# A change to a kernel

A Trainium2 kernel in Tile. Each change is traced through the code before it is run; then its result is given, and at the end why.

## The inputs

From the reference program:

~~~python
D_MODEL = 1024
BATCH = 1
SEQ = 512
DEPTH = 2
DEC_BATCH = 8
DEC_SEQ = 8
PAST_LEN = 4096
PAGE_SIZE = 128
N_MIXERS = 2
EXPAND = 2
D_INNER = EXPAND * D_MODEL
HEAD_DIM = 64
N_HEADS = D_INNER // HEAD_DIM
W_LORA = 96
A_LORA = 96
V_LORA = 64
POOL_WINDOWS = (2, 4, 8, 16)
N_POOL_GROUPS = len(POOL_WINDOWS)
POOL_GROUP = D_INNER // N_POOL_GROUPS
POOL_BUF = max(POOL_WINDOWS) - 1
N_RWKV = (DEPTH + 1) // 2
N_POOL = DEPTH // 2
NORM_EPS = 1e-6
GN_EPS = 64e-5
kernel_name = 'rwkv7_pool_hybrid_step'
_drawn_inputs = setup_inputs
def setup_inputs(seed: int = 0) -> dict:
    key = jax.random.key(seed)
    ks = iter(jax.random.split(key, 64))
    f32 = jnp.float32
    def nrm(shape, s):
        return jax.random.normal(next(ks), shape, f32) * s
    def uni(shape, lo, hi):
        return jax.random.uniform(next(ks), shape, f32, lo, hi)
    D, C, NR, NP = D_MODEL, D_INNER, N_RWKV, N_POOL
    NV = max(NR - 1, 0)
    return {
        'x_prompt': nrm((BATCH, SEQ, D), 1.0),
        'x_sample': nrm((DEC_BATCH, DEC_SEQ, D), 1.0),
        'state_shift': nrm((NR, DEC_BATCH, D), 1.0),
        'state_wkv': nrm((NR, DEC_BATCH, N_HEADS, HEAD_DIM, HEAD_DIM), 0.5),
        'state_pool': nrm((NP, DEC_BATCH, POOL_BUF, C), 1.0),
        'rwkv_norm': 1.0 + nrm((NR, D), 0.05),
        'rwkv_mu': uni((NR, 6, D), 0.0, 1.0),
        'rwkv_w_r': nrm((NR, D, C), D ** -0.5),
        'rwkv_w_k': nrm((NR, D, C), D ** -0.5),
        'rwkv_w_v': nrm((NR, D, C), D ** -0.5),
        'rwkv_w_z': nrm((NR, D, C), D ** -0.5),
        'rwkv_w0': uni((NR, C), -6.0, -1.0),
        'rwkv_w1': nrm((NR, D, W_LORA), D ** -0.5),
        'rwkv_w2': nrm((NR, W_LORA, C), 0.3 * W_LORA ** -0.5),
        'rwkv_a0': nrm((NR, C), 0.1),
        'rwkv_a1': nrm((NR, D, A_LORA), D ** -0.5),
        'rwkv_a2': nrm((NR, A_LORA, C), 0.5 * A_LORA ** -0.5),
        'rwkv_v0': nrm((NV, C), 0.1),
        'rwkv_v1': nrm((NV, D, V_LORA), D ** -0.5),
        'rwkv_v2': nrm((NV, V_LORA, C), 0.5 * V_LORA ** -0.5),
        'rwkv_k_k': 0.85 + nrm((NR, C), 0.05),
        'rwkv_k_a': 1.0 + nrm((NR, C), 0.05),
        'rwkv_r_k': nrm((NR, N_HEADS, HEAD_DIM), 0.1),
        'rwkv_gn_g': 1.0 + nrm((NR, C), 0.05),
        'rwkv_gn_b': nrm((NR, C), 0.02),
        'rwkv_w_o': nrm((NR, C, D), C ** -0.5),
        'pool_norm': 1.0 + nrm((NP, D), 0.05),
        'pool_w_in': nrm((NP, D, 2 * C), D ** -0.5),
        'pool_w_grp': nrm((NP, N_POOL_GROUPS, POOL_GROUP, POOL_GROUP), POOL_GROUP ** -0.5),
        'pool_b_grp': nrm((NP, N_POOL_GROUPS, POOL_GROUP), 0.02),
        'pool_scale': 1.0 + nrm((NP, C), 0.1),
        'pool_w_o': nrm((NP, C, D), C ** -0.5),
        'final_norm': 1.0 + nrm((D,), 0.05),
    }
def setup_inputs(seed=0):
    import zlib
    import numpy as np
    out = dict(_drawn_inputs(seed))
    spreads = {}
    factors = {'rwkv_w1': 4.3, 'rwkv_w2': 4.225, 'rwkv_gn_b': 6.145, 'pool_b_grp': 5.791}
    for name, (base, spread) in spreads.items():
        noise = np.random.default_rng([zlib.crc32(name.encode()), seed]).standard_normal(out[name].shape)
        drawn = base * np.exp(spread * noise) if base else spread * noise
        out[name] = __import__('jax').numpy.asarray(drawn.astype(out[name].dtype))
    for name, factor in factors.items():
        out[name] = (out[name] * factor).astype(out[name].dtype)
    return out
~~~

## The kernel

This version passes the check below. Parts that the changes do not touch are left out, as marked.

~~~python
import numpy as np
import concourse.bass as bass
import concourse.tile as tile
from concourse import mybir
F32 = mybir.dt.float32
F32R = mybir.dt.float32r
I32 = mybir.dt.int32
AF = mybir.ActivationFunctionType
ALU = mybir.AluOpType
PSUM = bass.MemoryType.PSUM
DRAM = bass.MemoryType.DRAM
ET = mybir.EngineType
AX = mybir.AxisListType.X
T = 576
TP = 512
HT = 288
KD = 8
KC = 16
# ... lines 19 to 46 left out
    same = s[:, None] // 8 == t[None, :] // 8
# ... lines 48 to 154 left out
        "618.4 574.7 325.4 381.7 652.8 847.5 "
    ),
}
# ... lines 158 to 163 stand in the diff
    def __getitem__(self, k):
        return self.get()[k]
class Plan:
    ENG = ["PE", "ACT", "DVE", "POOL", "SP", "NIL"]
    LAT = {"PE": {"PE": 0, "ACT": 197, "DVE": 196, "POOL": 224, "SP": 0}, "ACT": {"PE": 230, "ACT": 38, "DVE": 131, "POOL": 159, "SP": 0},
           "DVE": {"PE": 202, "ACT": 128, "DVE": 127, "POOL": 155, "SP": 0}, "POOL": {"PE": 150, "ACT": 75, "DVE": 75, "POOL": 102, "SP": 0},
# ... lines 170 to 173 left out
        self.bufs, self.ops, self.users = {}, [], {}
# ... lines 175 to 177 left out
    def op(self, eng, dur, fn, need=(), use=(), due=0.0, dense=0, work=(0.0, 0.0)):
# ... lines 179 to 181 left out
        if dense in (1, 2):
            work = (dur - 6.0, work[1] or 864.0)
        self.ops.append((eng, float(dur), fn, sorted(set(need)), list(use), float(due), dense, work, label, self.ctx[1]))
        return i
    def order(self):
        ops, bufs = self.ops, self.bufs
        due = [o[5] for o in ops]
# ... lines 189 to 203 left out
        tick, work, warm = 0, 0.0, True
        cand = {e: [] for e in self.ENG}
        taken = {b: [] for b in bufs}
        held, done = {}, {}
# ... lines 208 to 212 left out
        while any(cand.values()):
            best = None
            for e in self.ENG:
                lo, pick = 1e17, []
                for i in cand[e]:
# ... lines 218 to 226 stand in the diff
                        pick.append((t, i))
                        lo = min(lo, t)
                if not pick:
                    continue
                d = share + RATE * (lo - free[e]) > -1
                t, i = min(((t, i) for t, i in pick if t <= lo),
                           key=lambda x: (ops[x[1]][6] < 3, (ops[x[1]][6] > 0) != d if e == "PE" else 0, due[x[1]], x[1]))
# ... lines 234 to 243 left out
            if e == "PE":
                k = int(t // self.TICK)
                if k != tick:
                    warm = k == tick + 1 and work >= self.WARM
                    tick, work = k, 0.0
# ... lines 249 to 281 left out
def body(tc, nc, a):
    V, S, G, PE, SP = nc.vector, nc.scalar, nc.gpsimd, nc.tensor, nc.sync
    stack = []
    def pool(name, bufs=1, space=None):
# ... lines 286 to 301 left out
    ident, bones, ones = C("ident"), C("bones"), C("ones")
# ... lines 303 to 309 left out
      SP.dma_start(out=cst, in_=a["cst"][:, :CO["xinit"][0]])
      SP.dma_start(out=par, in_=a["par"])
      V.tensor_scalar(out=dcols(0), in0=pcols("w0"), scalar1=0.5, scalar2=None, op0=ALU.mult)
      V.tensor_scalar(out=dcols(1), in0=pcols("a0"), scalar1=0.5, scalar2=None, op0=ALU.mult)
      V.tensor_scalar(out=dcols(2), in0=pcols("kk"), scalar1=0.5, scalar2=None, op0=ALU.mult)
      V.tensor_scalar(out=dcols(3), in0=pcols("kk"), scalar1=-1.0, scalar2=None, op0=ALU.mult)
      V.tensor_scalar(out=dcols(4), in0=pcols("ka"), scalar1=0.5, scalar2=None, op0=ALU.mult)
      V.tensor_scalar(out=dcols(5), in0=pcols("ka"), scalar1=-0.5, scalar2=1.0, op0=ALU.mult, op1=ALU.add)
      V.tensor_tensor(out=dcols(6), in0=pcols("bgrp"), in1=pcols("scale"), op=ALU.mult)
# ... lines 319 to 322 left out
    def split(src, hi, lo, hi_eng=None, lo_eng=None):
        (hi_eng or S).copy(out=hi, in_=src) if (hi_eng or S) is S else hi_eng.tensor_copy(hi, src)
        (lo_eng or V).tensor_tensor(out=lo, in0=src, in1=hi.bitcast(F32), op=ALU.subtract)
    def load_w(src, lo_eng=None, nm="w", pool=None):
        wf = wp.tile([128, 8, 128], F32, tag="wf", name="wf_" + nm)
        SP.dma_start(out=wf, in_=src)
# ... lines 329 to 333 left out
        PE.matmul(out, wh, xh, start=first, stop=False)
        PE.matmul(out, wh, xl, start=False, stop=False)
        PE.matmul(out, wl, xh, start=False, stop=last)
# ... lines 337 to 349 left out
        V.tensor_scalar(out=x, in0=x, scalar1=mul, scalar2=eps, op0=ALU.mult, op1=ALU.add)
        V.tensor_scalar(out=t.bitcast(I32), in0=x.bitcast(I32), scalar1=1, scalar2=None, op0=ALU.logical_shift_right)
        V.tensor_tensor(out=y.bitcast(I32), in0=magic[:, :9], in1=t.bitcast(I32), op=ALU.subtract)
# ... lines 353 to 360 left out
    a_d = [dp.tile([128, T], F32, name=f"a_d{i}") for i in range(KC)]
    p_d = [dp.tile([128, T], F32, name=f"p_d{i}") for i in range(KC)]
    r_d = [dp.tile([128, T], F32, name=f"r_d{i}") for i in range(KC)]
# ... lines 364 to 369 left out
        def op(eng, dur, fn, need=(), use=(), due=0.0, dense=0, work=(0.0, 0.0)):
# ... lines 371 to 373 left out
        def buf(n, *i):
            w = T if n in BUFT and n not in ("sg", "L") else None
            return bf(n, *i)[:, :w] if w else bf(n, *i)
        def dma(dur, out, in_, need=(), use=(), due=0.0):
            def f():
                SP.dma_start(out=out(), in_=in_())
# ... lines 380 to 387 left out
            def f(k=k):
                S.activation(buf("mx", "sq", k), xn[k], AF.Square)
            e = op("ACT", 573, f, [lx[k]], [("mx", "sq", k)], -100)
            for h in range(2):
                def f(k=k, h=h):
                    PE.matmul(buf("s", "ssq", h)[:, :HT], ones, hs(buf("mx", "sq", k), h), start=k == 0, stop=k == KD - 1)
                mms.append(op("PE", 480, f, [e] + mms[-2:-1], [("mx", "sq", k), ("s", "ssq", h)], -100, 2, (0, 1152)))
        rse, urs = [], ("L", "rs")
        rs = lambda: buf(*urs)[:, :T]
        for h in range(2):
            def f(h=h):
                S.activation(hs(rs(), h), buf("s", "ssq", h)[:, :HT], AF.Sqrt, bias=eps_c, scale=1.0 / 1024.0)
            e = op("ACT", 384, f, mms, [("s", "ssq", h), urs], -100)
            def f(h=h):
                V.reciprocal(hs(rs(), h), hs(rs(), h))
# ... lines 403 to 408 left out
            def f(k=k):
                V.scalar_tensor_tensor(out=xn[k], in0=xn[k], scalar=P_("norm", k), in1=rs(), op0=ALU.mult, op1=ALU.mult)
            e = op("DVE", 729, f, rse + mms[2 * k:2 * k + 2], [urs], d)
            E, eng, cc = (V, "DVE", 0.55) if k in DXV else (G, "POOL", 1.0)
            def f(k=k, E=E):
                E.tensor_tensor(out=dx[k][:, 1:TP], in0=xn[k][:, 0:TP - 1], in1=xn[k][:, 1:TP], op=ALU.subtract)
# ... lines 415 to 427 left out
        def mix(i, k, hi, lo, need, use, due, lo_eng, tag="mx"):
            um = (tag, i, k)
            def f():
                V.scalar_tensor_tensor(out=buf(*um), in0=dx[k], scalar=P_("mu", 8 * i + k), in1=xn[k], op0=ALU.mult, op1=ALU.add)
# ... lines 432 to 434 left out
            def f():
                S.copy(out=hi(), in_=buf(*um))
            e = op("ACT", 573, f, [e], [um] + use, due + .5)
            def f():
                (V if lo_eng == "DVE" else G).tensor_tensor(out=lo(), in0=buf(*um), in1=hi().bitcast(F32), op=ALU.subtract)
# ... lines 440 to 442 left out
        def proj(key, inst, ws, wk, xs, xe, tag, nm, due, rows=128):
# ... lines 444 to 458 left out
        for i, nm, wk, oh, ol, due in ((1, "w1", "WZ", th_h, th_l, -60.0), (4, "a1", "WO", xa_h, xa_l, -60.0 + 2)):
# ... lines 460 to 465 left out
                def f(h=h, nm=nm):
                    S.activation(hs(buf("td", nm)[:96], h), buf("s", nm, h)[:96, :HT], AF.Tanh if nm == "w1" else AF.Copy)
                e.append(op("ACT", 291, f, mm, [("td", nm), ("s", nm, h)], due + 9))
            def f(oh=oh, nm=nm):
                S.copy(out=oh, in_=buf("td", nm)[:96])
            x = op("ACT", 573, f, e, [("td", nm)], due + 9)
            def f(oh=oh, ol=ol, nm=nm):
                V.tensor_tensor(out=ol, in0=buf("td", nm)[:96], in1=oh.bitcast(F32), op=ALU.subtract)
# ... lines 474 to 492 left out
                def f(m=m, h=h):
                    S.copy(out=hs(buf("ks", m), h), in_=buf("kv", "k", m, h)[:, :HT])
                ke.append(op("ACT", 291, f, [kmm[h]], [uks, ("kv", "k", m, h)], dk + 6))
            def f(m=m):
                S.activation(buf("kq", m), buf("ks", m), AF.Square, scale=P_("kk", m))
# ... lines 498 to 503 left out
                def f(m=m, h=h):
                    S.copy(out=hs(buf("vs", m), h), in_=buf("kv", "v", m, h)[:, :HT])
                ve.append(op("ACT", 291, f, [vmm[h]], [uvs, ("kv", "v", m, h)], d0 + 6))
            dma(819, lambda m=m: v_d[m], lambda m=m: buf("vs", m), ve, [uvs], d0 + 12)
            def f(m=m):
                V.transpose(buf("vt", m).rearrange("p b c i -> p c b i"), buf("vs", m).rearrange("p (c b j) -> p c b j", b=2, j=32))
# ... lines 510 to 514 left out
            def f(m=m):
                S.copy(out=buf("lh", m), in_=buf("lf", m))
            e = op("ACT", 307, f, [ld], [ulf, ulh], d0 - 4)
            def f(m=m):
                G.tensor_tensor(out=buf("ll", m), in0=buf("lf", m), in1=buf("lh", m).bitcast(F32), op=ALU.subtract)
# ... lines 520 to 530 left out
                    def f(h=h, ps=ps, ut=ut, bias=bias):
                        S.activation(hs(buf(*ut), h), buf(*ps)[:, :HT], AF.Tanh, bias=bias, scale=0.5)
# ... lines 533 to 536 left out
                def f(m=m, h=h, ps=ps):
                    PE.matmul(buf(*ps)[:, :HT], bones, hs(buf("kq", m), h), start=True, stop=True)
                e = op("PE", 480, f, [kqe], [ukq, ps], d0 + 4, 2, (0, 1152))
                smm.append(e)
                def f(m=m, h=h, ps=ps):
                    V.tensor_scalar(out=hs(buf("kq", m), h), in0=buf(*ps)[:, :HT], scalar1=1e-24, scalar2=None, op0=ALU.max)
                e2.append(op("DVE", 365, f, [e], [ukq, ps], d0 + 5))
            def f(m=m):
                V.reciprocal(buf("kq", m), buf("kq", m))
            e = op("DVE", 3669, f, e2, [ukq], d0 + 8)
            def f(m=m):
                V.scalar_tensor_tensor(out=buf("kq", m), in0=buf("ks", m), scalar=D_(2, m), in1=buf("kq", m), op0=ALU.mult, op1=ALU.mult)
# ... lines 549 to 555 left out
            def f(m=m):
                V.tensor_tensor_scan(out=buf("L", m), data0=scan, data1=buf("sg", m), initial=0.0, op0=ALU.mult, op1=ALU.add)
# ... lines 558 to 566 left out
            def f(m=m):
                S.activation(buf("kh", m), buf("ta", m), AF.Identity, bias=D_(5, m), scale=D_(4, m))
            e = op("ACT", 760, f, pre["a1"], [uta, ukh], d0 + 4)
            def f(m=m):
                G.tensor_tensor(out=buf("kh", m), in0=buf("ks", m), in1=buf("kh", m), op=ALU.mult)
            khe = op("POOL", 1360, f, [e] + ke, [uks, ukh], d0 + 5)
            dma(819, lambda m=m: kh_d[m], lambda m=m: buf("kh", m), [khe], [ukh], d0 + 16)
            def f(m=m):
                V.scalar_tensor_tensor(out=buf("ta", m), in0=buf("ta", m), scalar=1.0, in1=buf("kq", m), op0=ALU.add, op1=ALU.mult)
            tae = op("DVE", 669, f, [rec, e], [uta, ukq], d0 + 10)
            def f(m=m):
                V.scalar_tensor_tensor(out=buf("Pp", m), in0=buf("ks", m), scalar=D_(3, m), in1=buf("Pp", m), op0=ALU.mult, op1=ALU.mult)
# ... lines 579 to 582 left out
                def f(m=m, j=j, u=u):
                    V.tensor_tensor(out=buf("BK", m)[:, :, j, :], in0=c9(buf(*u)), in1=c9(buf("Pi", m)), op=ALU.mult)
# ... lines 585 to 595 left out
                def f(m=m, k=k):
                    V.transpose(buf("BT", m)[:, k].rearrange("p b i c -> p c b i"), buf("BS", m)[:, k].rearrange("p (c b j) -> p c b j", b=2, j=32))
# ... lines 598 to 612 left out
                def f(m=m, h=h):
                    S.activation(hs(buf("ks", "z", m), h), buf("kv", "z", m, h)[:, :HT], AF.Silu)
# ... lines 615 to 621 left out
    pa = pool("pa", 1)
# ... lines 623 to 638 left out
    WZ, WO = (tuple([wf] + [wlp.tile([128, 8, 128], F32R, name=f"w{x}_{n}") for x in "hl"]) for n in "zo")
    SETS = {"WZ": WZ, "WO": WO}
    WBUF = {**{s + x: (0, 1) for s in SETS for x in "01"}, "Wf": (0, 1)}
    def buffers(BUF, sb, ps, f32r=lambda n, i: False):
        live = {}
# ... lines 644 to 653 left out
    def weights(op, src, key, inst, due, need=(), lo="DVE", nc_=128):
        wf, wh, wl = (t[:, :, :nc_] for t in SETS[key])
        def f():
            SP.dma_start(out=wf, in_=src)
# ... lines 658 to 661 left out
            def f(sl=sl):
                S.copy(out=wh[:, sl], in_=wf[:, sl])
            e = op("ACT", 520, f, need=[ld], use=[("Wf", key, *inst), (key + str(j), *inst)], due=due)
            def f(sl=sl):
                (V if lo == "DVE" else G).tensor_tensor(out=wl[:, sl], in0=wf[:, sl], in1=wh[:, sl].bitcast(F32), op=ALU.subtract)
            out.append([op(lo, 602 if lo == "DVE" else 1200, f, need=[e], use=[("Wf", key, *inst), (key + str(j), *inst)], due=due + 1)])
        return out
    TT = [128, EXT]
    BUFT = ("ks", "kq", "vs", "td", "Pc", "Pp", "Pi", "ta", "kh", "mx")
    BUF = {**{n: (TT, b) for n, b in (("ks", 2), ("kq", 2), ("vs", 1), ("td", 1), ("sg", 1), ("L", 1), ("Pc", 2), ("Pp", 1),
# ... lines 672 to 676 left out
    plan = Plan()
    plan.nc = nc
# ... lines 679 to 683 left out
    TIb = []
    tail = {}
    def swap_psum():
        psA_cm.__exit__(None, None, None)
        tail["psL"] = tc.tile_pool(name="psL", bufs=1, space=PSUM)
        tail["ps"] = tail["psL"].__enter__()
    def swap_sbuf():
        close()
# ... lines 692 to 714 stand in the diff
           "TI": (0, NTI), "rd": (0, 3), **WBUF}
    LATE, _o = {}, 0
    for n, shape in (("ACC", [KD, T]), ("um", [2, 8, 64]), ("SS", [8, 64]), ("yc", [9, 64]), ("sq", [9, 64]), ("v", [T]), ("zl", [T]), ("zs", [T])):
# ... lines 718 to 728 left out
    def buf(n, *i):
        return late(n) if n in LATE else buf_l(n, *i)
    def v2(t):
        return t.rearrange("p (h i) -> p h i", h=2)
    plan.bufs.update({**{n: b for n, (_, b) in BUF.items()}, **{n: 1 for n in LATE}})
    def op(eng, dur, fn, need=(), use=(), **kw):
        need = list(need)
# ... lines 736 to 746 left out
    by = {}
    rlast = []
    def rproj(m):
        plan.at("r", m)
        due = 7.0 * m + P0 - 40
# ... lines 752 to 764 left out
        for dst, src, u in ((rt, p_d, uP), (kh, kh_d, uK), (vs, v_d, uV)):
            def f(dst=dst, src=src):
                SP.dma_start(out=dst(), in_=src[m])
            ld.append(op("SP", 819, f, use=[u], due=due))
        e1, e4 = [], []
        for h in range(2):
            pk, bk = ("oo", "r", m, h), ("oo", "b", m, h)
            mms = []
            for k in range(KD):
# ... lines 774 to 777 left out
                mms.append(op("PE", 367, f, need=ws[k // 4] + [xre[k]] + mms[-1:], use=[pk, (f"{wn}{k // 4}", "r", m)], due=due + .1 * (8 * h + k),
                              dense=2))
            rlast.append(mms[-1])
            def f(h=h, pk=pk):
                V.tensor_tensor(out=hs(rt(), h), in0=buf(*pk)[:, :HT], in1=hs(rt(), h), op=ALU.mult)
            e1.append(op("DVE", 369, f, need=mms + ld[:1], use=[pk, uP], due=due + 4))
            def f(h=h, pk=pk):
                V.scalar_tensor_tensor(out=hs(kh(), h), in0=buf(*pk)[:, :HT], scalar=P_("rk", m), in1=hs(kh(), h), op0=ALU.mult,
                                       op1=ALU.mult)
            e = op("DVE", 369, f, need=mms + ld[1:2], use=[pk, uK], due=due + 4)
            def f(h=h, bk=bk):
                PE.matmul(buf(*bk)[:, :HT], bones, hs(kh(), h), start=True, stop=True)
            e = op("PE", 490, f, need=[e], use=[bk, uK], due=due + 5, dense=2, work=(0, 1152))
            def f(h=h, bk=bk):
                V.tensor_tensor(out=hs(vs(), h), in0=buf(*bk)[:, :HT], in1=hs(vs(), h), op=ALU.mult)
            e = op("DVE", 369, f, need=[e, ld[2]], use=[bk, uV], due=due + 6)
            def f(h=h):
                S.activation(hs(vs(), h), hs(vs(), h), AF.Identity, bias=P_("gnb", m))
            e4.append(op("ACT", 427, f, need=[e], use=[uV], due=due + 6))
        def f():
            SP.dma_start(out=r_d[m], in_=rt())
        by["r", m] = op("SP", 819, f, need=e1, use=[uP], due=due + 4)
# ... lines 800 to 835 stand in the diff
                    dab = buf("AB", m)[r0:r0 + 64, :, c0:c0 + n, :].rearrange("p h c t -> p c h t")
                    sab = pt_[0:64, 0:n, ac].rearrange("p c (h t) -> p c h t", h=2)
                    if c0 < 8:
                        S.copy(out=dab, in_=sab)
# ... lines 840 to 845 left out
                def f(c0=c0, n=n, q=q, pk=pk, rc=rc, mi=mi):
                    pt_ = buf(*pk).rearrange("p (a b) -> p a b", b=128)
                    V.tensor_tensor(out=buf("W3", m)[:, q, c0:c0 + n, :], in0=pt_[:, 0:n, rc],
                                    in1=mi.unsqueeze(1).broadcast_to([128, n, 64]), op=ALU.mult)
# ... lines 850 to 857 stand in the diff
                evs += [e1, e2]
        by["A", m], by["A8", m] = evs, [am[8, 0], am[8, 1]]
        due += 12
        rdm, xdm = rd[m % 3], xd[m % 3]
# ... lines 862 to 869 left out
            def f(r=r):
                SP.dma_start(out=buf("R", m)[36 * r:36 * r + 36], in_=rdm)
            rr.append(op("SP", 410, f, need=wr, use=[("R", m), ("rd", m)], due=due + 1))
        E, eng, cost = (V, "DVE", 0.5) if m == 0 else (G, "POOL", 1.0)
        def f():
            SP.dma_start(out=buf("X", m).rearrange("p q t -> p (q t)"), in_=a["cst"][0:108, CO["xinit"][0]:CO["xinit"][1]])
# ... lines 876 to 889 left out
        for r in range(3):
            def f(r=r):
                n = len(range(r, 32, 3))
                SP.dma_start(out=xdm[r:32:3].rearrange("q b t -> b q t"), in_=buf("X", m)[36 * r:36 * r + 36, :n])
            xw.append(op("SP", 282, f, need=[x], use=[("X", m), ("rd", m)], due=due))
        TI = Later(lambda: TIb[m % NTI])
        ti = []
# ... lines 897 to 908 stand in the diff
            def f(h=h):
                zm = buf(*pk)
                for c in range(4 * h, 4 * h + 4):
                    for r0 in (0, 64):
                        PE.matmul(zm[r0 + 32:r0 + 64, 32 * c:32 * c + 32], buf("AB", m)[r0:r0 + 32, 1, c, :],
                                  buf("T1", m)[r0:r0 + 32, c, :], start=True, stop=True)
            z1.append(op("PE", 245, f, need=[t1], use=[("AB", m), ("T1", m), pk, ("ZM", m)], due=due + 1, work=(180, 119)))
        z2 = []
        for r0 in (32, 96):
            def f(r0=r0):
                S.copy(out=buf("ZM", m)[r0:r0 + 32].rearrange("p c t -> p (c t)"), in_=buf(*pk)[r0:r0 + 32, 0:256])
            z2.append(op("ACT", 264, f, need=z1, use=[pk, ("ZM", m)], due=due + 2))
        z3 = []
        for h in range(2):
            def f(h=h):
                x12 = buf(*px_)
# ... lines 925 to 936 stand in the diff
        plan.at("c", m)
        due = P0 + (m - 1) * PER + 8
        TI = Later(lambda: TIb[m % NTI])
        uRA, uUV, uSV, uBKT, uPc, uSS, uTI = (("RA", m), ("UV", m), ("SV", m), ("BKT", m), ("Pc", m), ("SS", m), ("TI", m))
        def f():
            SP.dma_start(out=buf("Pc", m), in_=p_d[m])
# ... lines 943 to 946 left out
        def f():
            SP.dma_start(out=fl(buf("UV", m)[64:128]), in_=vrows)
        lUV = op("SP", 819, f, need=rw, use=[uUV], due=due + 2)
        def f():
            SP.dma_start(out=fl(buf("SV", m)[64:128, 0:2]), in_=vrows[:, 0:2])
        lSV = [op("SP", 410, f, use=[uSV], due=due)]
# ... lines 953 to 958 stand in the diff
        def f():
            SP.dma_start(out=buf("SS", m), in_=a["swkv"][m])
        lSS = op("SP", 728, f, use=[uSS], due=due + 10)
        idn = []
        for q in range(2):
            def f(q=q):
                r0 = 64 * q
                S.copy(out=buf("SV", m)[r0:r0 + 64, 2 * q:2 * q + 2, 8, :], in_=v2(ident[r0:r0 + 64, r0:r0 + 64]))
            idn.append(op("ACT", 147, f, need=lSV, use=[uSV], due=due + 10))
        due = P0 + m * PER
# ... lines 969 to 1003 stand in the diff
        for c in range(8):
            d = due + 3 * c
# ... lines 1006 to 1020 stand in the diff
                        V.tensor_copy(o, v2(dsp))
                    else:
                        V.scalar_tensor_tensor(out=o, in0=SV[r0:r0 + 64, 2 * q:2 * q + 2, c, :],
                                               scalar=buf("Pc", m)[r0:r0 + 64, 64 * c + 63:64 * c + 64], in1=v2(dsp),
                                               op0=ALU.mult, op1=ALU.add)
                SVe[c + 1].append(op("DVE", 131 if c == 0 else 196, f, need=[mm, lPc],
                                     use=[ck, uSV, uPc] + ([("FS", m)] if c == 7 else []), due=d, dense=3))
        def f():
# ... lines 1029 to 1052 stand in the diff
                def f(q=q, b=b):
                    S.activation(v2(buf("um", m)[:, q, b, :]), buf("UV", m)[:, 2 * q:2 * q + 2, 8, :], AF.Copy,
                                 scale=C("seq")[:, b:b + 1])
                msk.append(op("ACT", 240, f, need=UVe[8], use=[uUV, ("um", m)], due=due + 12))
        def f():
            G.tensor_tensor(out=buf("SS", m), in0=buf("SS", m),
# ... lines 1059 to 1070 stand in the diff
        def f():
# ... lines 1072 to 1091 stand in the diff
        due = P0 + (m + 1) * PER
        sk, yk, uyc, usq, usm = ("sx", m), ("yy", m), ("yc", m), ("sq", m, 0), ("sm", m)
        ys = by["y", m]
# ... lines 1095 to 1110 stand in the diff
            V.tensor_tensor(out=buf("yc", m)[:, 0:8], in0=buf(*yk).rearrange("p (c i) -> p c i", i=64),
                            in1=sm(1)[:, 0:8].unsqueeze(2).broadcast_to([128, 8, 64]), op=ALU.subtract)
        c9 = dve(602, f, [mn], [usm, yk, uyc], due)
        def f():
            S.activation(buf("sq", m, 0), buf("yc", m), AF.Square)
        sq = op("ACT", 573, f, need=[c8, c9], use=[uyc, usq], due=due + 1)
        def f():
            V.tensor_reduce(out=sm(2), in_=buf("sq", m, 0), op=ALU.add, axis=AX)
        x = dve(669, f, [sq], [usq, usm], due + 2)
        def f():
            V.tensor_scalar(out=sm(2), in0=sm(2), scalar1=1.0 / 64.0, scalar2=GN_EPS, op0=ALU.mult, op1=ALU.add)
# ... lines 1122 to 1126 left out
        def f():
            V.tensor_tensor(out=sm(3).bitcast(I32), in0=magic[:, :9], in1=sm(0).bitcast(I32), op=ALU.subtract)
        x = dve(78, f, [x], [usm], due + 3)
        for _ in range(3):
            def f():
                V.tensor_tensor(out=sm(0), in0=sm(3), in1=sm(3), op=ALU.mult)
            x = dve(78, f, [x], [usm], due + 3)
            def f():
                V.scalar_tensor_tensor(out=sm(0), in0=sm(0), scalar=-0.5, in1=sm(2), op0=ALU.mult, op1=ALU.mult)
            x = dve(78, f, [x], [usm], due + 3)
            def f():
                V.scalar_tensor_tensor(out=sm(3), in0=sm(0), scalar=1.5, in1=sm(3), op0=ALU.add, op1=ALU.mult)
            x = dve(78, f, [x], [usm], due + 3)
        ym = []
        for c0, c1 in ((0, 5), (5, 9)):
            def f(c0=c0, c1=c1):
                yc = buf("yc", m)[:, c0:c1]
                G.tensor_tensor(out=yc, in0=yc, in1=sm(3)[:, c0:c1].unsqueeze(2).broadcast_to([128, c1 - c0, 64]), op=ALU.mult)
            ym.append(op("POOL", 151 + 134 * (c1 - c0), f, need=[x], use=[uyc, usm], due=due + 4))
        ug, uv, uz = ("sq", m, 1), ("v", m), ("zl", m)
        def f():
            SP.dma_start(out=buf("v", m), in_=bv_d[m])
        lv = op("SP", 819, f, need=[by["bv", m]], use=[uv], due=due - 4)
        def f():
            SP.dma_start(out=buf("zl", m), in_=z_d[m])
        lz = op("SP", 819, f, need=[by["z", m]] if m >= NZ else [], use=[uz], due=due - 2)
        gd = []
        for h, (c0, c1) in enumerate(((0, 5), (5, 9))):
            pk = ("pa", "y", m, h)
            def f(c0=c0, c1=c1, pk=pk):
# ... lines 1157 to 1165 stand in the diff
            e = dve(64 + 67 * (c1 - c0), f, [mm, lv], [pk, uv, ug], due + 7)
            def f(c0=c0, c1=c1):
                g = buf(*ug).rearrange("p c i -> p (c i)")[:, 64 * c0:64 * c1]
                G.tensor_tensor(out=g, in0=g, in1=buf("zl", m)[:, 64 * c0:64 * c1], op=ALU.mult)
            e = op("POOL", 151 + 134 * (c1 - c0), f, need=[e, lz], use=[ug, uz], due=due + 8)
            def f(c0=c0, c1=c1):
                S.copy(out=buf("gh", m)[:, 64 * c0:64 * c1], in_=buf(*ug).rearrange("p c i -> p (c i)")[:, 64 * c0:64 * c1])
# ... lines 1173 to 1178 left out
        for mo in range(KD):
            for h in range(2):
# ... lines 1181 to 1185 left out
                mm = op("PE", 367, f, need=gd + ws[mo // 4], use=[("gh", m), ("gl", m), (f"WO{mo // 4}", m), pk],
# ... lines 1187 to 1193 left out
        due = P0 + m * PER - 20.0
# ... lines 1195 to 1206 left out
            def f(h=h, pk=pk):
                S.activation(hs(buf("zs", m), h), buf(*pk)[:, :HT], AF.Silu)
            es.append(op("ACT", 291, f, need=mms, use=[pk, ("zs", m)], due=due + 1.8 * (8 * h + 8)))
        def f():
            SP.dma_start(out=z_d[m], in_=buf("zs", m))
# ... lines 1212 to 1216 left out
        def f(k=k):
            SP.dma_start(out=buf("ACC")[:, k, :], in_=a["xT"][:, k, :])
# ... lines 1219 to 1260 left out
        V.tensor_scalar(out=t, in0=xt, scalar1=P_("pnorm", m), scalar2=None, op0=ALU.mult)
# ... lines 1262 to 1337 left out
        V.scalar_tensor_tensor(out=y, in0=X2[:, m, :], scalar=P_("fnorm", m), in1=RS, op0=ALU.mult, op1=ALU.mult)
        SP.dma_start(out=a["o_y"][m], in_=y)
# ... lines 1340 to 1343 left out
def lay_in(i):
    f = np.ascontiguousarray
    A = {n: np.asarray(v) for n, v in i.items()}
# ... lines 1347 to 1381 left out
    return (c(y[None, :512]), c(y[512:].reshape(8, 8, 1024)), c(shp[None, 0:1]), c(wp), c(pl[None, 0:1]),
            c(shp[None, 1:9]), c(ws), c(pl[None, 1:9]))
def kernel(**inputs):
# ... lines 1385 to 1391 stand in the diff
        aps[n] = nc.dram_tensor("in_" + n, v.shape, mybir.dt.from_np(v.dtype), kind="ExternalInput").ap()
    for n, s in OUTS.items():
        aps[n] = nc.dram_tensor(n, s, F32, kind="ExternalOutput").ap()
# ... lines 1395 to 1398 left out
~~~

## The check

Each version is built for the chip and then run in the instruction-level simulator with its race detector on. The run must end, and the outputs must be finite and agree with the reference within bounds. A version can fail by a data race, a semaphore race, a deadlock, NaN or inf, wrong values, a read of memory that it has not written, or a refusal by the build. The simulator fills memory that was never written with NaN and refuses most reads of bytes that still belong to an earlier tile. Tile gives a tile its slot at its first write; tiles of one tag take their slots in the order in which the code first writes them, while other ready work may be reordered; a deadlock over slots is found when the kernel is built. The race detector takes semaphore waits and drains, with what follows from them, as order. Queue order serves between TensorE's matmuls and transposes, except in the row-tile case below; on another engine it does not order a compute instruction's write after an earlier compute instruction's read, whatever the distance. It also counts as data races, when nothing orders them, two engines on one PSUM bank and 32-partition quadrant, reads included; two matmuls from different row tiles of one tiling mode into one bank and quadrant; and two Pool instructions in which different Q7 cores both read or both write the same 16 partitions, the cores being counted from each operand's start partition. A wait on an engine's compute instruction covers its earlier compute instructions. Most reads of SBUF or PSUM bytes last written under another tensor's name are refused, padding included.

## Change 1, to the kernel above

~~~diff
--- before.py
+++ after.py
@@ -158,6 +158,7 @@
 DUE = {f"{_s}.{_i}": float(_v) for _s, _t in DUES.items() for _i, _v in enumerate(_t.split()) if _v != "-"}
 DXV, MK, ML, MV, MZ, MR = (0, 1), (0, 1, 2, 3), (), (0, 2, 4, 6), (), (0, 2, 4, 6)
 NTI, NZ = 3, 2
+NRA = 3
 class Later:
     def __init__(self, get):
         self.get = get
@@ -218,9 +219,11 @@
                     t = max(ready[i], free[e])
                     if ops[i][6] == 1 and share < 0:
                         t = max(t, free[e] - share / RATE)
+                    new = {}
                     for u in ops[i][4]:
                         if u not in held:
-                            q, n = taken[u[0]], bufs[u[0]]
+                            q, n = taken[u[0]], bufs[u[0]] - new.get(u[0], 0)
+                            new[u[0]] = new.get(u[0], 0) + 1
                             if len(q) >= n:
                                 t = max(t, done.get(q[-n], 1e18))
                     if t < 1e17:
@@ -692,23 +695,20 @@
         close()
         tail["lp"] = pool("lp", 1)
         for i in range(NTI):
-            TIb.append(tail["lp"].tile([128, 9, 64], F32, name=f"TI{i}"))
+            TIb.append(tail["lp"].tile([128, 9, 128], F32, name=f"TI{i}"))
     plan.at("x", 0)
     b1 = plan.op("NIL", 0, swap_psum, fps)
     b2 = plan.op("NIL", 0, swap_sbuf, fps + fsb)
     def clear():
         for i in range(NTI):
-            for r0 in (32, 96):
-                G.memset(TIb[i][r0:r0 + 32, :, 0:32], 0.0)
-            for r0 in (0, 64):
-                G.memset(TIb[i][r0:r0 + 32, 8, 32:64], 0.0)
+            G.memset(TIb[i], 0.0)
     b3 = plan.op("POOL", 700 * NTI, clear, [b2], due=-1000)
     rd = [dp.tile([36, 32, 32], F32, name=f"rd{i}") for i in range(3)]
     xd = [dp.tile([32, 36, 32], F32, name=f"xd{i}") for i in range(3)]
-    BUF = {"RA": ([128, 3, T], 4), "BK": ([128, 9, 128], 1), "Pc": ([128, T], 2), "UV": ([128, 4, 9, 32], 2),
+    BUF = {"RA": ([128, 9, 256], NRA), "BK": ([128, 9, 128], 1), "Pc": ([128, T], 2), "UV": ([128, 4, 9, 32], 2),
            "SV": ([128, 4, 9, 32], 2), "BKT": ([128, 128, 9], 2), "W3": ([128, 2, 9, 64], 4),
            "AB": ([128, 2, 9, 32], 2), "R": ([108, 32, 32], 1), "X": ([108, 11, 32], 1), "tm": ([108, 11, 32], 1),
-           "T1": ([128, 8, 32], 1), "ZM": ([128, 8, 32], 1), "rhs": ([128, 64], 2), "rhs8": ([128, 64], 1),
+           "T1": ([128, 8, 32], 1), "ZM": ([128, 8, 32], 1), "rhs": ([128, 128], 2), "rhs8": ([128, 128], 1),
            "FS": ([128, 64], 1), "sm": ([128, 4, 9], 2),
            "gh": ([128, T], 2), "gl": ([128, T], 2),
            "pa": (None, 2), "yy": (None, 1), "ch": (None, 2), "sx": (None, 1), "oo": (None, 2),
@@ -800,36 +800,42 @@
         def f():
             SP.dma_start(out=bv_d[m], in_=vs())
         by["bv", m] = op("SP", 819, f, need=e4, use=[uV], due=due + 20)
+    def ra(m, q, c):
+        return buf("RA", m)[64 * q:64 * q + 64, c].rearrange("p (s j) -> p s j", j=64)[:, 2 * q:2 * q + 2]
     def prep(m):
         plan.at("p", m)
         due = P0 + (m - 2) * PER
         uRA = ("RA", m)
         def f():
-            SP.dma_start(out=buf("RA", m)[0:64, 0, :], in_=a_d[m][0:64])
+            SP.dma_start(out=buf("RA", m)[0:64, :, 64:128], in_=a_d[m][0:64].rearrange("p (c j) -> p c j", j=64))
         l1 = op("SP", 410, f, use=[uRA], due=due - 10)
         def f():
-            SP.dma_start(out=buf("RA", m)[64:128, 2, :], in_=a_d[m][64:128])
+            SP.dma_start(out=buf("RA", m)[64:128, :, 128:192], in_=a_d[m][64:128].rearrange("p (c j) -> p c j", j=64))
         l2 = op("SP", 410, f, use=[uRA], due=due - 10)
         def f():
-            SP.dma_start(out=buf("RA", m)[:, 1, :], in_=r_d[m])
+            for r0, o in ((0, 0), (64, 192)):
+                SP.dma_start(out=buf("RA", m)[r0:r0 + 64, :, o:o + 64], in_=r_d[m][r0:r0 + 64].rearrange("p (c j) -> p c j", j=64))
         l3 = op("SP", 819, f, need=[by["r", m]], use=[uRA], due=due - 10)
         def f():
             SP.dma_start(out=buf("BK", m), in_=bk_d[m].rearrange("p (c x) -> p c x", x=128))
         l4 = op("SP", 1638, f, use=[("BK", m)], due=due - 10)
         evs, rde, last, am = [], [[], [], [], []], [], {}
         for c0, n in ((0, 4), (4, 4), (8, 1)):
+            pks = [("pa", "A", m, c0, q) for q in range(2)]
+            def f(c0=c0, n=n, pks=pks):
+                pts = [buf(*pk).rearrange("p (a b) -> p a b", b=128) for pk in pks]
+                for c in range(c0, c0 + n):
+                    for q in range(2):
+                        r0 = 64 * q
+                        PE.matmul(pts[q][:, c - c0, :], buf("BK", m)[r0:r0 + 64, c, :],
+                                  ra(m, q, c), start=True, stop=True)
+            mm = op("PE", 224 * n + 200, f, need=[l1, l2, l3, l4], use=[uRA, ("BK", m), *pks, ("AB", m), ("W3", m)], due=due + c0, work=(213 * n, 460 * n))
             for q in range(2):
                 r0 = 64 * q
-                pk = ("pa", "A", m, c0, q)
-                def f(c0=c0, n=n, q=q, r0=r0, pk=pk):
-                    pt_ = buf(*pk).rearrange("p (a b) -> p a b", b=128)
-                    for c in range(c0, c0 + n):
-                        PE.matmul(pt_[:, c - c0, :], buf("BK", m)[r0:r0 + 64, c, :],
-                                  buf("RA", m)[r0:r0 + 64, q:q + 2, 64 * c:64 * c + 64], start=True, stop=True)
-                mm = op("PE", 218 * n, f, need=[l1, l2, l3, l4], use=[uRA, ("BK", m), pk, ("AB", m), ("W3", m)], due=due + c0, work=(213 * n, 230 * n))
+                pk = pks[q]
+                plan.n += q
                 am[c0, q] = mm
-                ac = slice(0, 64) if q == 0 else slice(64, 128)
-                rc = slice(64, 128) if q == 0 else slice(0, 64)
+                ac, rc = slice(64 - r0, 128 - r0), slice(r0, r0 + 64)
                 mi, ms = (C("mi"), C("ms")) if c0 < 8 else (C("mi8"), C("ms8"))
                 def f(c0=c0, n=n, q=q, r0=r0, pk=pk, ac=ac, ms=ms):
                     pt_ = buf(*pk).rearrange("p (a b) -> p a b", b=128)
@@ -850,8 +856,8 @@
                 e1 = op("DVE", 68 + 67 * n, f, need=[mm, e], use=[pk, ("W3", m)], due=due + c0)
                 def f(c0=c0, n=n, q=q, pk=pk, ac=ac, ms=ms):
                     pt_ = buf(*pk).rearrange("p (a b) -> p a b", b=128)
-                    dst = buf("RA", m)[64:128, 0, :] if q == 0 else buf("RA", m)[0:64, 2, :]
-                    V.tensor_tensor(out=dst[:, 64 * c0:64 * (c0 + n)].rearrange("p (c j) -> p c j", j=64),
+                    r0, r1 = 64 * q, 64 - 64 * q
+                    V.tensor_tensor(out=buf("RA", m)[r1:r1 + 64, c0:c0 + n, 64 + r0:128 + r0],
                                     in0=pt_[64:128, 0:n, ac], in1=ms[64:128].unsqueeze(1).broadcast_to([64, n, 64]),
                                     op=ALU.mult)
                 e2 = op("DVE", 68 + 67 * n, f, need=[mm, e], use=[pk, uRA], due=due + c0)
@@ -897,12 +903,13 @@
         for q in range(4):
             def f(q=q):
                 r0, h = 64 * (q // 2) + 32 * (q % 2), q % 2
-                SP.dma_start(out=TI[r0:r0 + 32, :, 32 * h:32 * h + 32], in_=xdm[:, 9 * q:9 * q + 9])
+                SP.dma_start(out=TI[r0:r0 + 32, :, 64 * (q // 2) + 32 * h:64 * (q // 2) + 32 * h + 32], in_=xdm[:, 9 * q:9 * q + 9])
             ti.append(op("SP", 205, f, need=xw, use=[("TI", m), ("rd", m)], due=due + 3))
         due += 5
         def f():
-            V.transpose(buf("T1", m), TI[:, 0:8, 0:32])
-        t1 = op("DVE", 335, f, need=ti, use=[("TI", m), ("T1", m)], due=due)
+            for r0 in (0, 64):
+                V.transpose(buf("T1", m)[r0:r0 + 64], TI[r0:r0 + 64, 0:8, r0:r0 + 32])
+        t1 = op("DVE", 670, f, need=ti, use=[("TI", m), ("T1", m)], due=due)
         pk, px_ = ("pa", "z", m), ("pa", "x", m)
         z1 = []
         for h in range(2):
@@ -925,12 +932,12 @@
                 for c in range(4 * h, 4 * h + 4):
                     for r0 in (0, 64):
                         PE.matmul(x12[r0:r0 + 32, 32 * c:32 * c + 32], buf("ZM", m)[r0 + 32:r0 + 64, c, :],
-                                  TI[r0 + 32:r0 + 64, c, 32:64], start=True, stop=True)
+                                  TI[r0 + 32:r0 + 64, c, r0 + 32:r0 + 64], start=True, stop=True)
             z3.append(op("PE", 360, f, need=z2, use=[("ZM", m), px_, ("TI", m)], due=due + 3, work=(180, 60)))
         z4 = []
         for r0 in (0, 64):
             def f(r0=r0):
-                S.copy(out=TI[r0:r0 + 32, 0:8, 32:64], in_=buf(*px_)[r0:r0 + 32, 0:256].rearrange("p (c t) -> p c t", t=32))
+                S.copy(out=TI[r0:r0 + 32, 0:8, r0 + 32:r0 + 64], in_=buf(*px_)[r0:r0 + 32, 0:256].rearrange("p (c t) -> p c t", t=32))
             z4.append(op("ACT", 264, f, need=z3, use=[px_, ("TI", m)], due=due + 4))
         by["TI", m], by["TI8", m] = z4, ti
     def recur(m):
@@ -953,6 +960,11 @@
         def f():
             SP.dma_start(out=fl(buf("SV", m)[0:64, 2:4]), in_=vrows[:, 2:4])
         lSV.append(op("SP", 410, f, use=[uSV], due=due))
+        def f():
+            for q in range(2):
+                G.memset(buf("SV", m)[64 * q:64 * q + 64, 2 * q:2 * q + 2, 0, :], 0.0)
+        lSV.append(op("POOL", 240, f, use=[uSV], due=due))
+        plan.n -= 1
         def f():
             SP.dma_start(out=buf("BKT", m), in_=bkt_d[m].rearrange("k b j a x -> (k b j) (a x)").rearrange("p (i c) -> p i c", c=9))
         lBKT = op("SP", 1638, f, need=rw, use=[uBKT], due=due + 3)
@@ -969,35 +981,23 @@
         UVe, SVe, ust, pa_ = {}, {0: lSV}, {}, {}
         def hop_rhs(c, tile, lo, need, due):
             def f():
-                RA, SV = buf("RA", m), buf("SV", m)
-                rh = tile()[:, lo:lo + 64]
-                for q in range(2):
-                    r0, k0 = 64 * q, 64 - 64 * q
-                    if c == 0:
-                        PE.matmul(rh[r0:r0 + 64], RA[k0:k0 + 64, 2 * q, 0:64], SV[k0:k0 + 64, 2 * q:2 * q + 2, c, :],
-                                  start=True, stop=True)
-                    else:
-                        PE.matmul(rh[r0:r0 + 64], RA[:, 2 * q, 64 * c:64 * c + 64], SV[:, 2 * q:2 * q + 2, c, :],
-                                  start=True, stop=True)
+                PE.matmul(tile()[:, lo:lo + 128], buf("RA", m)[:, c, 64:192], buf("SV", m)[:, :, c, :], start=True, stop=True)
             return f
         def hop(c, bk, key, lo, need, due):
             tile = lambda: buf(*key)
             dn = 3 if c < 8 else 0
             rk = (bk, m, c)
-            mm = op("PE", 165, hop_rhs(c, tile, lo, need, due), need=need, use=[uRA, uSV, key], due=due, work=(110, 267 if dn else 100), dense=dn)
+            mm = op("PE", 224, hop_rhs(c, tile, lo, need, due), need=need, use=[uRA, uSV, key], due=due, work=(213, 512), dense=dn)
             def f():
-                S.copy(out=buf(*rk), in_=tile()[:, lo:lo + 64])
-            e = op("ACT", 104, f, need=[mm], use=[key, rk], due=due, dense=dn)
+                S.copy(out=buf(*rk), in_=tile()[:, lo:lo + 128])
+            e = op("ACT", 157, f, need=[mm], use=[key, rk], due=due, dense=dn)
             def f():
-                for q in range(2):
-                    r0 = 64 * q
-                    PE.matmul(tile()[r0:r0 + 64, lo + 64:lo + 128], TI[r0:r0 + 64, c, :], buf(*rk)[r0:r0 + 64],
-                              start=True, stop=True)
-            mm = op("PE", 165, f, need=[e] + (by["TI", m] if c < 8 else by["TI8", m]), use=[key, rk, uTI], due=due, work=(110, 86), dense=dn)
+                PE.matmul(tile()[:, lo + 128:lo + 256], TI[:, c, :], buf(*rk), start=True, stop=True)
+            mm = op("PE", 224, f, need=[e] + (by["TI", m] if c < 8 else by["TI8", m]), use=[key, rk, uTI], due=due, work=(213, 512), dense=dn)
             es = []
             for q in range(2):
                 def f(q=q):
-                    S.copy(out=buf("UV", m)[0:64, 2 * q:2 * q + 2, c, :], in_=v2(tile()[64 * q:64 * q + 64, lo + 64:lo + 128]))
+                    S.copy(out=buf("UV", m)[0:64, 2 * q:2 * q + 2, c, :], in_=v2(tile()[64 * q:64 * q + 64, lo + 128 + 64 * q:lo + 192 + 64 * q]))
                 es.append(op("ACT", 104, f, need=[mm, lUV], use=[key, uUV], due=due, dense=dn))
             return es
         ck = ("ch", m)
@@ -1006,15 +1006,13 @@
             by["slot", m, c] = len(plan.ops)
             UVe[c] = hop(c, "rhs", ck, 0, SVe[c] + by["A", m], d)
             def f(c=c):
-                for q in range(2):
-                    PE.matmul(buf(*ck)[64 * q:64 * q + 64, 128:192], buf("BKT", m)[:, 64 * q:64 * q + 64, c],
-                              buf("UV", m)[:, 2 * q:2 * q + 2, c, :], start=True, stop=True)
-            mm = op("PE", 165, f, need=UVe[c] + [lBKT], use=[ck, uBKT, uUV], due=d, work=(110, 267), dense=3)
+                PE.matmul(buf(*ck)[:, 256:384], buf("BKT", m)[:, :, c], buf("UV", m)[:, :, c, :], start=True, stop=True)
+            mm = op("PE", 224, f, need=UVe[c] + [lBKT], use=[ck, uBKT, uUV], due=d, work=(213, 512), dense=3)
             SVe[c + 1] = []
             for q in range(2):
                 def f(c=c, q=q):
                     r0 = 64 * q
-                    dsp = buf(*ck)[r0:r0 + 64, 128:192]
+                    dsp = buf(*ck)[r0:r0 + 64, 256 + 64 * q:320 + 64 * q]
                     SV = buf("SV", m)
                     o = SV[r0:r0 + 64, 2 * q:2 * q + 2, c + 1, :] if c < 7 else v2(buf("FS", m)[r0:r0 + 64])
                     if c == 0:
@@ -1029,24 +1027,23 @@
             SP.dma_start(out=a["o_wkvp"][m], in_=buf("FS", m))
         op("SP", 182, f, need=SVe[8], use=[("FS", m)], due=due + PER)
         sk = ("sx", m)
-        rst = []
-        for j in range(4):
-            def f(j=j):
-                RA, SS = buf("RA", m), buf("SS", m)
-                t = buf(*sk)[:, 0:128].rearrange("p (s t) -> p s t", s=2)
-                for b in (2 * j, 2 * j + 1):
-                    for q in range(2):
-                        r0 = 64 * q
-                        PE.matmul(t[r0:r0 + 64, :, 8 * b:8 * b + 8], SS[r0:r0 + 64, b, :],
-                                  RA[r0:r0 + 64, q:q + 2, TP + 8 * b:TP + 8 * b + 8], start=True, stop=True)
-            rst.append(op("PE", 330, f, need=[lSS] + by["A8", m], use=[uRA, uSS, sk], due=due + 3, work=(100, 57)))
+        def f():
+            SS = buf("SS", m)
+            t = buf(*sk)[:, 0:128].rearrange("p (s t) -> p s t", s=2)
+            for b in range(8):
+                for q in range(2):
+                    r0 = 64 * q
+                    PE.matmul(t[r0:r0 + 64, :, 8 * b:8 * b + 8], SS[r0:r0 + 64, b, :],
+                              ra(m, q, 8)[:, :, 8 * b:8 * b + 8], start=True, stop=True)
+        plan.n += 3
+        rst = [op("PE", 700, f, need=[lSS] + by["A8", m], use=[uRA, uSS, sk], due=due + 3, work=(400, 228))]
         rse = []
         for q in range(2):
             def f(q=q):
-                S.copy(out=buf("RA", m)[64 * q:64 * q + 64, q:q + 2, TP:T],
+                S.copy(out=ra(m, q, 8),
                        in_=buf(*sk)[64 * q:64 * q + 64, 0:128].rearrange("p (s t) -> p s t", s=2))
             rse.append(op("ACT", 158, f, need=rst, use=[uRA, sk], due=due + 4))
-        UVe[8] = hop(8, "rhs8", sk, 0, rse + idn + by["A", m], due + 5)
+        UVe[8] = hop(8, "rhs8", sk, 128, rse + idn + by["A", m], due + 5)
         msk = []
         for q in range(2):
             for b in range(8):
@@ -1059,12 +1056,12 @@
                             in1=buf("Pc", m)[:, TP + 7:T:8].unsqueeze(2).broadcast_to([128, 8, 64]), op=ALU.mult)
         ssm = op("POOL", 1001, f, need=rst + [lPc], use=[uSS, uPc], due=due + 8)
         pk = ("pa", "S", m)
-        pm = []
-        for q in range(2):
-            def f(q=q):
+        def f():
+            for q in range(2):
                 PE.matmul(buf(*pk)[64 * q:64 * q + 64, :], buf("BKT", m)[:, 64 * q:64 * q + 64, 8],
                           buf("um", m)[:, q].rearrange("p b i -> p (b i)"), start=True, stop=True)
-            pm.append(op("PE", 460, f, need=msk[8 * q:8 * q + 8] + [lBKT], use=[uBKT, ("um", m), pk], due=due + 18, work=(450, 1444)))
+        plan.n += 1
+        pm = [op("PE", 1000, f, need=msk + [lBKT], use=[uBKT, ("um", m), pk], due=due + 18, work=(860, 2888))]
         def f():
             V.tensor_tensor(out=buf("SS", m), in0=buf("SS", m), in1=buf(*pk).rearrange("p (b i) -> p b i", i=64), op=ALU.add)
         e = op("DVE", 602, f, need=pm + [ssm], use=[uSS, pk], due=due + 18)
@@ -1072,20 +1069,27 @@
             SP.dma_start(out=a["o_wkvs"][m], in_=buf("SS", m))
         op("SP", 728, f, need=[e], use=[uSS], due=due + 24)
         ys = []
-        for c in range(9):
-            key, lo = (("yy", m), 64 * c) if c < 8 else (sk, 128)
-            def f(c=c, key=key, lo=lo):
+        for cs in ((0, 1, 2, 3), (4, 5, 6, 7), (8,)):
+            key, lo = (("yy", m), 0) if cs[0] < 8 else (sk, -128)
+            def f(cs=cs, key=key, lo=lo):
                 RA, SV, UV, W3 = (buf(n, m) for n in ("RA", "SV", "UV", "W3"))
-                o = buf(*key)[:, lo:lo + 64]
-                for q in range(2):
-                    r0 = 64 * q
-                    if c > 0:
-                        PE.matmul(o[r0:r0 + 64], RA[r0:r0 + 64, 1, 64 * c:64 * c + 64],
-                                  SV[r0:r0 + 64, 2 * q:2 * q + 2, c, :], start=True, stop=False)
-                for q in range(2):
-                    PE.matmul(o[64 * q:64 * q + 64], W3[:, q, c, :], UV[:, 2 * q:2 * q + 2, c, :], start=c == 0, stop=True)
-            nd = UVe[c] + by["A", m] + (SVe[c] if c < 8 else rse + idn)
-            ys.append(op("PE", 325 if c else 165, f, need=nd, use=[uRA, uSV, uUV, ("W3", m), key], due=due + (3 * c + 4 if c < 8 else 12), work=(240 if c else 100, 403 if c else 173)))
+                t = buf(*key)
+                for c in cs:
+                    for q in range(2):
+                        r0, o = 64 * q, lo + 64 * c
+                        if c > 0:
+                            PE.matmul(t[r0:r0 + 64, o:o + 64], RA[r0:r0 + 64, c, 3 * r0:3 * r0 + 64],
+                                      SV[r0:r0 + 64, 2 * q:2 * q + 2, c, :], start=c in (1, 8), stop=False, skip_group_check=True)
+                for c in cs:
+                    for q in range(2):
+                        r0, o = 64 * q, lo + 64 * c
+                        PE.matmul(t[r0:r0 + 64, o:o + 64], W3[:, q, c, :], UV[:, 2 * q:2 * q + 2, c, :], start=False, stop=True,
+                                  skip_group_check=True)
+            nd = by["A", m] + [x for c in cs for x in UVe[c] + (SVe[c] if c < 8 else rse + idn)] + ys[:1]
+            n = len(cs)
+            ys.append(op("PE", 240 * n + 200, f, need=nd, use=[uRA, uSV, uUV, ("W3", m), key], due=due + (3 * cs[-1] + 4 if n > 1 else 12),
+                         work=(220 * n, 403 * n)))
+            plan.n += n - 1
         by["y", m] = ys
     def after(m):
         plan.at("o", m)
@@ -1095,16 +1099,16 @@
         sm = lambda j: buf("sm", m)[:, j]
         dve = lambda dur, f, need, use, due: op("DVE", dur, f, need=need, use=use, due=due)
         def f():
-            V.tensor_reduce(out=sm(0)[:, 8:9], in_=buf(*sk)[:, 128:192], op=ALU.add, axis=AX)
-        r8 = dve(131, f, [ys[8]], [sk, usm], due)
+            V.tensor_reduce(out=sm(0)[:, 8:9], in_=buf(*sk)[:, 384:448], op=ALU.add, axis=AX)
+        r8 = dve(131, f, [ys[2]], [sk, usm], due)
         def f():
             V.tensor_reduce(out=sm(0)[:, 0:8], in_=buf(*yk).rearrange("p (c i) -> p c i", i=64), op=ALU.add, axis=AX)
-        r9 = dve(598, f, ys[:8], [yk, usm], due)
+        r9 = dve(598, f, ys[:2], [yk, usm], due)
         def f():
             V.tensor_scalar(out=sm(1), in0=sm(0), scalar1=1.0 / 64.0, scalar2=None, op0=ALU.mult)
         mn = dve(73, f, [r8, r9], [usm], due)
         def f():
-            V.tensor_scalar(out=buf("yc", m)[:, 8], in0=buf(*sk)[:, 128:192], scalar1=sm(1)[:, 8:9], scalar2=None,
+            V.tensor_scalar(out=buf("yc", m)[:, 8], in0=buf(*sk)[:, 384:448], scalar1=sm(1)[:, 8:9], scalar2=None,
                             op0=ALU.subtract)
         c8 = dve(192, f, [mn], [usm, sk, uyc], due)
         def f():
@@ -1157,9 +1161,9 @@
                 for c in range(c0, c1):
                     for q in range(2):
                         r0 = 64 * q
-                        PE.matmul(buf(*pk)[r0:r0 + 64, 64 * (c - c0):64 * (c - c0) + 64], buf("yc", m)[r0:r0 + 64, c, :],
-                                  ident[r0:r0 + 64, r0:r0 + 64], start=True, stop=True)
-            mm = op("PE", 165 * (c1 - c0), f, need=[ym[h]], use=[pk, uyc, ug], due=due + 6, work=(110 * (c1 - c0), 105 * (c1 - c0)))
+                        PE.matmul(buf(*pk)[r0:r0 + 64, 64 * (c - c0):64 * (c - c0) + 64], buf("yc", m)[:, c, :],
+                                  ident[:, r0:r0 + 64], start=True, stop=True)
+            mm = op("PE", 118 * (c1 - c0) + 150, f, need=[ym[h]], use=[pk, uyc, ug], due=due + 6, work=(110 * (c1 - c0), 105 * (c1 - c0)))
             def f(c0=c0, c1=c1, pk=pk):
                 V.scalar_tensor_tensor(out=buf(*ug).rearrange("p c i -> p (c i)")[:, 64 * c0:64 * c1], in0=buf(*pk)[:, :64 * (c1 - c0)], scalar=P_("gng", m),
                                        in1=buf("v", m)[:, 64 * c0:64 * c1], op0=ALU.mult, op1=ALU.add)
@@ -1385,7 +1389,7 @@
     import concourse.bacc as bacc
     from concourse.bass_utils import run_bass_kernel_spmd
     ins = lay_in(inputs)
-    nc = bacc.Bacc("TRN2", target_bir_lowering=False, num_devices=1)
+    nc = bacc.Bacc("TRN2", target_bir_lowering=False, num_devices=1, dynamic_dma_scratch_size=1024)
     aps, arrays = {}, {}
     for n, v in ins.items():
         arrays["in_" + n] = v
~~~

### Trace

1. Hunks in order.
- `NRA = 3`; the planner counts several new buffers of one tag per op.
- `TI` grows to [128,9,128], cleared by one `G.memset`. `RA` becomes [128,9,256] × 3; `rhs`, `rhs8` become [128,128].
- `ra(m,q,c)` view; `RA` loads move to columns 64:128, 128:192, 0:64, 192:256; A matmuls of both q merge, using two "pa" tiles; `ac`, `rc` and the e2 destination change.
- `TI` writes, `T1` transpose, z3, z4 move to block-diagonal columns.
- Pool memset of `SV` chunk 0; both hop matmuls and the BKT matmul become 128×128; ck columns 0:128, 128:256, 256:384.
- `rst` and `pm` merge; `hop(8)` uses sk at lo = 128.
- `ys` forms three groups with new start flags; chunk 8 lands at sk 384:448.
- `yc` transpose contracts over 128 partitions; DMA scratch set to 1024.

2. RA layout. For q = 0, `ra` is partitions 0:64, columns 0:128 = (r, a); for q = 1, partitions 64:128, columns 128:256 = (a, r). So `ac` = 64:128, `rc` = 0:64 for q = 0, and `ac` = 0:64, `rc` = 64:128 for q = 1, as the new slices give. e2 writes partitions 64:128 × columns 64:128 (q = 0) and 0:64 × 128:192 (q = 1). Hop reads `[:, c, 64:192]`: four blocks, written by l1, e2(q0), e2(q1), l2. `ys` reads `3*r0:3*r0+64`, columns 0:64 or 192:256, both from l3. The two unwritten corners (0:64 × 192:256, 64:128 × 0:64) have no printed reader.

3. Is `SV[:, :, c, :]` fully written before hop reads it? Rows 64:128 × 0:2 and rows 0:64 × 2:4 come from the two lSV DMAs. The diagonal blocks come from the new memset at c = 0 (appended to `lSV`, which is `SVe[0]`), from `SVe[c]` for c = 1..7, and from `idn` at c = 8. Off-diagonal products are finite cross-head terms. The memsets start at partitions 0 and 64 with one operand each. Counted from the start partition, core k covers 16k.. and 64+16k.., which are disjoint partitions, so between these two memsets the Q7 rule is not met.

4. TI. The full memset zeroes off-diagonal blocks, so `TI[:, c, :]` maps rows of head q only to outputs of head q; the copy takes `lo+128+64q : lo+192+64q` on partitions 64q, the diagonal block. The DMA for q = 0..3 writes (0:32, 0:32), (32:64, 32:64), (64:96, 64:96), (96:128, 96:128). z4 writes (r0:r0+32, r0+32:r0+64). The transposes read (r0:r0+64, r0:r0+32), whose lower half is the memset's zero, and in and out start at the same partition. `UV[:, :, c, :]` for the BKT matmul: rows 0:64 from both `es` copies, rows 64:128 from `lUV`. `dsp` at 256+64q is the diagonal block.

5. Space. Per partition RA goes 4×6912 = 27648 to 3×9216 = 27648; TI grows 3×2304 = 6912; rhs grows 768. The total cannot be formed from printed lines. The Trainium skill, "SBUF — State Buffer", describes the 16 KiB scratch as the SWDGE descriptor ring; every printed DMA is on SP, so the cut frees about 15 KiB against 7.7 KiB of growth. PSUM columns end at 384 (ck) and 448 (sk), below 512.

6. Row tiles. A matmuls alternate row tiles 0 and 64 but write `pts[0]` and `pts[1]`, separate tiles and so separate banks. With "pa" at 2 buffers each A op needs both free. In the planner the first new use has n = 2 and the second n = 1, so it waits for `q[-2]` and `q[-1]`; the order is feasible once earlier holders finish. In `rst`, row tile 0 writes quadrants 0–1 and row tile 64 writes quadrants 2–3. In `ys` the 64-row matmuls split the same way; the 128-row W3 matmuls are another tiling mode, served by queue order.

7. `ys` flags on the yy tile, first group `cs = (0,1,2,3)`, lo = 0. First loop: c = 0 is skipped; c = 1 has `start=True` at columns 64:128, for q = 0 and q = 1. The Trainium skill, "PSUM — Partial Sum Buffer", states that a first matmul clears the written-bits of the whole bank on the quadrants it writes, and that a later matmul overwrites where the bit is clear and adds where it is set. After c = 1, all four quadrants are clear except 64:128. c = 2 and 3 overwrite 128:192 and 192:256. Second loop: c = 0 finds columns 0:64 clear and overwrites; c = 1..3 add. The page warns that groups open at once in one bank × quadrant cannot each have a first matmul that clears it; one idiom it gives is disjoint columns and one first matmul per bank × quadrant; both hold.

8. Second group, c = 4..7: no start. Are columns 256:512 still clear? `ys[:1]` in `nd` places it after the first group, which cleared them and wrote only 0:256. The first loop overwrites, the second adds. For the next m, c = 1 clears again, which the single yy buffer permits only after r9 and c9 of the previous m. The yy bank is one tile, so no other first matmul hits it in between.

9. Third group: o = −128 + 512 = 384, `start=True` at c = 8 for both q, then W3 adds at 384:448. Earlier groups in sk (rst 0:128, hop 128:256 and 256:384) are single start/stop matmuls, so clearing bits harms none. `nd` holds `UVe[8]` and `rse`, ACT readers of the bank; the third, the copy into `rhs8`, comes before `UVe[8]`. In `rst`, sixteen matmuls each start and stop, and data outside a cleared group's columns stays.

10. Is c = 0's `start=False, stop=True` with no own start accepted, and c = 2..7 likewise? Each such call carries `skip_group_check=True`; its exact scope is not printed. The columns 0:64 and 128:512 are first written by non-start matmuls; with the bits clear these overwrite and read nothing, and the simulator follows the bits.

11. `yc` transpose: `yc[:, c, :]` (128×64) against `ident[:, r0:r0+64]` gives out[i, j] = yc[r0+j, c, i], the former value, provided `ident` is a 128×128 identity; its slices `ident[r0:r0+64, r0:r0+64]` at r0 = 64 need that form. All partitions of `yc` are finite and written before `ym[h]`. Merged ops keep the union of needs (`msk`, `lSS`, `by["A8"]`); `plan.n` edits touch labels for due times, whose lines are left out.

12. Weighing. No printed line gives a certain fault. The possible ones, ranked: a refusal over the group flags, or by the builder over the scratch argument or space (step 5, 10); a slot deadlock from RA at 3 buffers or the paired "pa" use (step 6); a stale bit in yy. The riskiest new access is the startless write to yy columns 256:512, closed by `start=c in (1, 8)` together with `+ ys[:1]`. The forecast is a pass.

Verdict before the run: it passes the check (chance of passing: 70 in 100).

### Result

The version passed the check.

## Why change 1 passed

A near version deadlocked:

~~~text
DeadlockException: Deadlock detected!
Tile paA_9_8_1_9217 (needed by I-9219, InstMatmult from kernel.py::826) is waiting for a slot of tag 'pa' of pool 'psL' (bufs=2); all of that tag's slots are held by paA_9_4_1_9135, paA_9_8_0_9216.
Tile BK10_9230 (needed by I-9231, InstDMACopy from kernel.py::816) is waiting for a slot of tag 'BK' of pool 'lp' (bufs=1); all of that tag's slots are held by BK9_8715.
If the tiles on a line above must be live at the same time, raise bufs= for their tag or give some of them another tag.
  line 1395, in kernel: with tile.TileContext(nc, schedule_with_timeline_sim=True) as tc:
~~~

From that version to this one (the hunks that bear on the fault; 8 others are left out):

~~~diff
--- before.py
+++ after.py
@@ -219,7 +220,9 @@
                     if ops[i][6] == 1 and share < 0:
                         t = max(t, free[e] - share / RATE)
+                    new = {}
                     for u in ops[i][4]:
                         if u not in held:
-                            q, n = taken[u[0]], bufs[u[0]]
+                            q, n = taken[u[0]], bufs[u[0]] - new.get(u[0], 0)
+                            new[u[0]] = new.get(u[0], 0) + 1
                             if len(q) >= n:
                                 t = max(t, done.get(q[-n], 1e18))
~~~

The weakest place is the merged A op. Its `use` holds `*pks`, two new tiles of tag "pa", and `"pa": (None, 2)` gives two slots, so both earlier holders must be finished first.

The old test, `q, n = taken[u[0]], bufs[u[0]]`, checked `q[-2]` for both tiles and never `q[-1]`. With `bufs[u[0]] - new.get(u[0], 0)`, the first tile gets n = 2 and the second n = 1, so the op is also planned after `q[-1]` is done.

The near version lacked this count, and its message fits. At m = 9, c0 = 8, `paA_9_8_0_9216` has taken the one free slot. `paA_9_8_1_9217` waits while `paA_9_4_1_9135`, likely `q[-1]`, still holds the other. Likely the readers that would release it were ordered behind work that needs I-9219; the message does not name them. `BK10_9230` is likely a consequence: the stuck matmul reads `buf("BK", m)`, so `BK9_8715` keeps the single slot.

The rule comes from the message and the code: tiles live together need that many free slots of their tag. The kernel before the change was safe because each A op took one `pk`. A version that differs only in the planner lines was not run.

The trace in hindsight. Step 6 decided it: n = 2, then n = 1, waiting on `q[-2]` and `q[-1]`. Step 12 ranked this below a refusal.

Step 2 is false for chunk 8: "both from l3". There the last writer of those columns, and of the l1 and l2 blocks, is `S.copy(out=ra(m, q, 8), ...)`; `rse` in the needs orders it.

Step 5's "7.7 KiB" is also false: 6912 + 768 = 7680 bytes, which is 7.5 KiB.

Steps 5 (scratch saving, space total), 6 (`taken`, `done` updates), 10 (scope of `skip_group_check`) and 11 (`ident`, `plan.n`) rested on left-out lines or a guess.

The result settles for the build and simulator: space fits, the startless matmuls are accepted and correct, and `RA` at 3 buffers does not deadlock. The chip was not run.

To carry over. When ops are merged so that one op first writes several tiles of one tag, check that the slot accounting counts each new tile against `bufs` and places the op after that many earlier holders are released.
